# A change to a kernel

A Trainium2 kernel in Tile for eight cores. Each change is traced through the code before it is run; then its result is given, and at the end why.

## The inputs

From the reference program:

~~~python
D_MODEL = 1024
BATCH = 1
SEQ = 2048
DEPTH = 1
CHUNK = 64
HEAD_DIM = 64
CONV_GROUPS = 8
CONV_DIM = CONV_GROUPS * HEAD_DIM
RWKV_HEADS = 8
RWKV_DIM = RWKV_HEADS * HEAD_DIM
MIX_DIM = CONV_DIM + RWKV_DIM
CONV_K = 3
DECAY_RANK = 64
ICLR_RANK = 64
GATE_RANK = 160
D_FF = 2816
RWKV_COLS = 3 * RWKV_DIM + DECAY_RANK + ICLR_RANK + GATE_RANK
IN_COLS = 3 * CONV_DIM + RWKV_COLS
RMS_EPS = 1e-6
GN_EPS = HEAD_DIM * 1e-5
kernel_name = 'hybrid_shortconv_rwkv7_convffn_block'
_drawn_inputs = setup_float32
def setup_float32(seed: int = 0) -> dict:
    key = jax.random.key(0)
    ks = iter(jax.random.split(key, 32))
    nrm = lambda shape, s: jax.random.normal(next(ks), shape, jnp.float32) * s
    L = DEPTH
    return {
        'x': jax.random.normal(next(ks), (BATCH, SEQ, D_MODEL), jnp.float32),
        'pre_mix_g': 1.0 + nrm((L, D_MODEL), 0.02),
        'w_in': nrm((L, D_MODEL, IN_COLS), D_MODEL ** -0.5),
        'conv_a_w': nrm((L, CONV_K, CONV_DIM), 0.5),
        'shift_mu': jax.random.uniform(next(ks), (L, RWKV_COLS), jnp.float32),
        'w0': jax.random.uniform(next(ks), (L, RWKV_DIM), jnp.float32, -6.0, 0.0),
        'w2': nrm((L, DECAY_RANK, RWKV_DIM), 0.1),
        'a0': nrm((L, RWKV_DIM), 0.1),
        'a2': nrm((L, ICLR_RANK, RWKV_DIM), ICLR_RANK ** -0.5),
        'g2': nrm((L, GATE_RANK, RWKV_DIM), GATE_RANK ** -0.5),
        'k_k': 0.85 + nrm((L, RWKV_DIM), 0.02),
        'k_a': 1.0 + nrm((L, RWKV_DIM), 0.02),
        'r_k': nrm((L, RWKV_HEADS, HEAD_DIM), 0.1),
        'lnx_w': 1.0 + nrm((L, RWKV_DIM), 0.02),
        'lnx_b': nrm((L, RWKV_DIM), 0.01),
        'w_out': nrm((L, MIX_DIM, D_MODEL), MIX_DIM ** -0.5),
        'post_mix_g': 1.0 + nrm((L, D_MODEL), 0.02),
        'pre_ffn_g': 1.0 + nrm((L, D_MODEL), 0.02),
        'w_up': nrm((L, D_MODEL, 2 * D_FF), D_MODEL ** -0.5),
        'ffn_conv_w': nrm((L, CONV_K, 2 * D_FF), 0.5),
        'ffn_conv_b': nrm((L, 2 * D_FF), 0.01),
        'w_down': nrm((L, D_FF, D_MODEL), D_FF ** -0.5),
        'post_ffn_g': 1.0 + nrm((L, D_MODEL), 0.02),
    }
def setup_float32(seed=0):
    import zlib
    import numpy as np
    out = dict(_drawn_inputs(seed))
    spreads = {}
    factors = {'w2': 3.252,
     'a0': 3.448,
     'k_k': 15.791,
     'k_a': 5.65,
     'lnx_w': 6.178,
     'lnx_b': 29.639,
     'post_mix_g': 3.467,
     'pre_ffn_g': 3.44,
     'ffn_conv_b': 5.976,
     'post_ffn_g': 17.191}
    for name, (base, spread) in spreads.items():
        noise = np.random.default_rng([zlib.crc32(name.encode()), seed]).standard_normal(out[name].shape)
        drawn = base * np.exp(spread * noise) if base else spread * noise
        out[name] = __import__('jax').numpy.asarray(drawn.astype(out[name].dtype))
    for name, factor in factors.items():
        out[name] = (out[name] * factor).astype(out[name].dtype)
    return out
def setup_inputs():
    return {k: jnp.asarray(v).astype(jnp.bfloat16) for k, v in setup_float32(0).items()}
~~~

## The kernel

This version passes the check below. Parts that the changes do not touch are left out, as marked.

~~~python
import numpy as np
import ml_dtypes
import concourse.bass as bass
from concourse import mybir
from concourse.replica_groups import get_cc_xor_peer_info
BF = mybir.dt.bfloat16
F32 = mybir.dt.float32
ACT = mybir.ActivationFunctionType
ALU = mybir.AluOpType
NCORE = 8
TOK = 256
NIN = 260
NM = 258
LN2 = 0.6931471805599453
def input_shard_spec():
    return {}
C_ID, C_IST, C_CST, C_BON, C_MA, C_MR, C_MP, C_SC, C_ONE, C_END = (
    0, 128, 192, 256, 384, 448, 512, 576, 832, 960)
def _consts():
    c = np.zeros((128, C_END), np.float32)
    c[:, C_ID:C_ID + 128] = np.eye(128)
    i64 = np.eye(64)
# ... lines 23 to 34 left out
def _pidtab():
    tb = np.zeros((8, 128, 17), np.float32)
    for p in range(8):
        tb[p, :, 0] = float(p > 0)
        tb[p, :, 1 + p] = 1.0
        if p > 0:
            tb[p, :, 9 + p - 1] = 1.0
    return tb.reshape(8 * 128, 17)
def kernel(tc, ins, outs):
    nc = tc.nc
    out = outs[0]
    V, S, G, P = nc.vector, nc.scalar, nc.gpsimd, nc.tensor
    cst_d = nc.inline_tensor(_consts(), name="cst_tab")
    pid_d = nc.inline_tensor(_pidtab(), name="pid_tab")
    def mm(o, l, r, start=True, stop=True):
        return P.matmul(o, l, r, start=start, stop=stop, skip_group_check=True)
    def bc(ap, n):
        return ap.unsqueeze(2).to_broadcast(list(ap.shape) + [n])
# ... lines 53 to 55 left out
    wpool = es.enter_context(tc.sbuf_pool(name="wpool", bufs=8))
    mid = contextlib.ExitStack()
    psA = mid.enter_context(tc.psum_pool(name="psA", bufs=1))
    A = mid.enter_context(tc.sbuf_pool(name="A", bufs=1))
# ... lines 60 to 64 left out
    x_tm = [A0.tile([128, 1024], BF, name=f"x_tm{i}") for i in range(2)]
    x_h = A0.tile([4, 1024], BF, name="x_h")
    pm = pers.tile([128, 17], F32, name="pm")
    cst = pers.tile([128, C_END], BF, name="cst")
    par1 = pers.tile([128, 128], BF, name="par1")
    par = pers.tile([128, 128], BF, name="par")
# ... lines 71 to 84 left out
    w2p = pers.tile([128, 512], BF, name="w2p")
    a2p = pers.tile([128, 512], BF, name="a2p")
    g2a = pers.tile([128, 512], BF, name="g2a")
    g2b = pers.tile([32, 512], BF, name="g2b")
    V.memset(w2p[64:128, :], 0.0)
    V.memset(a2p[0:64, :], 0.0)
    def prow(eng, t, base, row, name, src, n):
        eng.dma_start(out=t[row:row + n, :], in_=src.rearrange("(n p) -> n p", p=128))
        off[name] = base + row
# ... lines 94 to 103 left out
    def wload(src, shape, pool=wpool, tag="w", bufs=8):
        t = pool.tile([128, 4096], BF, name="wslot", tag=tag, bufs=bufs)
        n = shape[0] * shape[1]
        v = t[:, 0:n].rearrange("p (a b) -> p a b", b=shape[1])
        nc.sync.dma_start(out=v, in_=src)
        return v
    w_in = ins["w_in"][0].rearrange("(k p) c -> p k c", p=128)
    WL = wload(w_in[:, :, 3072:3360], (8, 288))
    nc.sync.dma_start(out=w2p[0:64, :], in_=ins["w2"][0])
    nc.sync.dma_start(out=a2p[64:128, :], in_=ins["a2"][0])
    Wk = wload(w_in[:, :, 2048:2560], (8, 512))
    Wr = wload(w_in[:, :, 1536:2048], (8, 512))
    Wv = wload(w_in[:, :, 2560:3072], (8, 512))
    nc.sync.dma_start(out=g2a[:], in_=ins["g2"][0, 0:128, :])
    nc.sync.dma_start(out=g2b[:], in_=ins["g2"][0, 128:160, :])
    wgate = []
    def late(src):
        t = wpool.tile([128, 4096], BF, name="wslot", tag="w", bufs=8)
        v = t[:].rearrange("p (a b) -> p a b", b=512)
        wgate.append((v, src))
        return v
    WgB = late(w_in[:, :, 0:512])
    WhA = late(w_in[:, :, 1024:1536])
    WgC = late(w_in[:, :, 512:1024])
    w_o = ins["w_out"][0].rearrange("(k p) c -> p k c", p=128)
    WO = [late(w_o[:, :, i * 512:(i + 1) * 512]) for i in range(2)]
# ... lines 130 to 134 left out
    pf = pers.tile([128, 80], F32, name="pf")
    pd = pers.tile([128, 64], F32, name="pd")
    fc = pers.tile([128, 176], F32, name="fc")
    xT = pers.tile([128, 8, NM], BF, name="xT")
    yT = pers.tile([128, 8, NM], BF, name="yT")
    every = pers.tile([128, 8, 528], BF, name="every")
    mine = pers.tile([128, 528], BF, name="mine")
    ohI = pers.tile([128, 16, 64], BF, name="ohI")
    def PF(name, i):
        return pf[:, off[name] + i:off[name] + i + 1]
    def pm_tile(name="mmp"):
        return psA.tile([128, 512], F32, name=name, tag="ps", bufs=8)
    def pw_tile(name="wkp"):
        return psA.tile([128, 512], F32, name=name, tag="ps", bufs=8)
    xnT = A.tile([128, 8, NIN], BF, name="xnT")
    rkb = A.tile([128, 4, 128], BF, name="rkb")
    sqs = A0.tile([128, 1024], BF, name="sqs")
    xn = [A0.tile([128, 1024], BF, name=f"xn{i}") for i in range(2)]
    xm = A0.tile([4, 1024], BF, name="xm")
    eps_r = pers.tile([128, 1], F32, name="eps_r")
    V.memset(eps_r[:], 1e-6)
    def AF(*args, **kw):
        with tc.issue_after(first.ins):
            return S.activation(*args, **kw)
    pt = psA.tile([128, 32], BF, name="pt", tag="ps", bufs=8)
    P.transpose(pt[:], par1[0:32, :], ident[0:32, 0:32])
    V.tensor_copy(pf[:, 0:32], pt[:])
    mu0 = off["mu"]
    V.tensor_scalar(xm[:], x_h[:], pm[0:4, 0:1], None, ALU.mult)
    tph = psA.tile([128, 8, 4], BF, name="tph", tag="ps", bufs=8)
    for k in range(8):
        P.transpose(tph[:, k, :], xm[:, k * 128:(k + 1) * 128], ident[0:4, 0:4])
    xhT = A0.tile([128, 8, 4], F32, name="xhT")
    V.tensor_copy(xhT[:], tph[:])
    xhq = A0.tile([128, 8, 4], BF, name="xhq")
# ... lines 170 to 173 left out
    rh = A0.tile([128, 8], F32, name="rh")
    with tc.manual_schedule(engines={mybir.EngineType.Activation}):
        for i in range(2):
            s1 = A0.tile([128, 4], F32, name=f"s1_{i}")
            AF(sqs[:], x_tm[i][:], ACT.Square, scale=1.0 / 32, accum_out=s1[:, 0:1])
            AF(s1[:, 1:2], s1[:, 0:1], ACT.Ln, bias=eps_r[:])
            AF(s1[:, 2:3], s1[:, 1:2], ACT.Exp, scale=-0.5)
            V.tensor_scalar(xn[i][:], x_tm[i][:], s1[:, 2:3], None, ALU.mult)
        AF(rh[:, 0:4], psh[:, 0:4], ACT.Ln, scale=1.0 / 1024, bias=eps_r[:])
        rmsx = AF(rh[:, 4:8], rh[:, 0:4], ACT.Exp, scale=-0.5)
        tload = S.preload_act_table_set("sigmoid_and_others")
    V.tensor_copy(xT[:, :, 0:2], xhT[:, :, 2:4])
    V.tensor_tensor(xhT[:], xhT[:], bc(pf[:, 0:8], 4), ALU.mult)
    V.tensor_tensor(xnT[:, :, 0:4], xhT[:], rh[:, 4:8].unsqueeze(1).to_broadcast([128, 8, 4]), ALU.mult)
    V.tensor_scalar(pd[:, 0:15], pf[:, mu0:mu0 + 15], -1.0, 1.0, ALU.mult, ALU.add)
    def xT_part(i):
        for hf in range(2):
            tp = psA.tile([128, 4, 128], BF, name="tp", tag="ps", bufs=8)
            for k in range(4):
                kk_ = hf * 4 + k
                P.transpose(tp[:, k, :], x_tm[i][:, kk_ * 128:(kk_ + 1) * 128], ident)
            V.tensor_copy(xT[:, hf * 4:hf * 4 + 4, 2 + i * 128:130 + i * 128], tp[:])
    def xnT_part(i):
        for hf in range(2):
            tp = psA.tile([128, 4, 128], BF, name="tp", tag="ps", bufs=8)
            for k in range(4):
                kk_ = hf * 4 + k
                P.transpose(tp[:, k, :], xn[i][:, kk_ * 128:(kk_ + 1) * 128], ident)
            V.tensor_tensor(xnT[:, hf * 4:hf * 4 + 4, 4 + i * 128:132 + i * 128], tp[:],
                            bc(pf[:, hf * 4:hf * 4 + 4], 128), ALU.mult)
    xnT_part(0)
    xnT_part(1)
# ... lines 206 to 209 left out
    A1 = e1.enter_context(tc.sbuf_pool(name="A1", bufs=1, reuse_waits="tile"))
    def proj(w, c0, n):
        ps = pm_tile()
        for k in range(8):
            last = mm(ps[0:n, 0:NIN], w[:, k, c0:c0 + n], xnT[:, k, :], k == 0, k == 7)
        proj.last = last
        return ps
    def shifted(w, c0, n, mi, dst, dve=False):
        ps = proj(w, c0, n)
        t = A1.tile([128, NM], BF, name="sh", tag="sh", bufs=4)
        if dve:
            V.tensor_scalar(t[0:n, :], ps[0:n, 1:1 + NM], pf[0:n, mu0 + mi:mu0 + mi + 1], None, ALU.mult)
        else:
            S.activation(t[0:n, :], ps[0:n, 1:1 + NM], ACT.Copy, scale=pf[0:n, mu0 + mi:mu0 + mi + 1])
        V.scalar_tensor_tensor(dst, ps[0:n, 2:2 + NM], pd[0:n, mi:mi + 1], t[0:n, :], ALU.mult, ALU.add)
    tanhs = []
    def gate_act(fn, o, i_, **kw):
        with tc.issue_after(tload.ins):
            tanhs.append(S.activation(o, i_, fn, **kw))
    manual = contextlib.ExitStack()
    manual.enter_context(tc.manual_schedule(engines={mybir.EngineType.PE}))
    lo = A1.tile([128, NM], BF, name="lo")
    shifted(WL, 0, 128, 12, lo[:])
    gate_mm = proj.last
    gdq = [A1.tile([128, NM], BF, name="gdq0"), A1.tile([32, NM], BF, name="gdq1")]
    shifted(WL, 128, 128, 13, gdq[0][:])
# ... lines 236 to 238 left out
    sz = A1.tile([128, 4, TOK], F32, name="sz")
    sa = A1.tile([128, 4, NM], BF, name="sa")
    g = A.tile([128, 4, NM], BF, name="g")
    for i in range(4):
        ps = pw_tile()
        mm(ps[:, 0:NM], w2p[:, i * 128:(i + 1) * 128], lo[:])
        gate_act(ACT.Sigmoid, sz[:, i, :], ps[:, 2:NM], bias=PF("w0", i))
        ps = pw_tile()
        mm(ps[:, 0:NM], a2p[:, i * 128:(i + 1) * 128], lo[:])
        gate_act(ACT.Sigmoid, sa[:, i, :], ps[:, 0:NM], bias=PF("a0", i))
    for i in range(2):
        gate_act(ACT.Sigmoid, gdq[i][:], gdq[i][:])
    with contextlib.ExitStack() as st_:
        for t_ in tanhs:
            st_.enter_context(tc.issue_after(t_.ins))
        lnexp = S.preload_act_table_set("natural_log_exp_and_others")
    def AE(*args, **kw):
        with tc.issue_after(lnexp.ins):
            return S.activation(*args, **kw)
    kkb = A.tile([128, 4, 128], BF, name="kkb")
    def params2():
        pt = psA.tile([128, 48], BF, name="pt", tag="ps", bufs=8)
        P.transpose(pt[:], par[0:48, :], ident[0:48, 0:48])
        V.tensor_copy(pf[:, 32:80], pt[:])
        V.tensor_tensor(pd[:, 32:36], pf[:, off["kk"]:off["kk"] + 4], pf[:, off["kk"]:off["kk"] + 4], ALU.mult)
        V.tensor_scalar(pd[:, 28:32], pf[:, off["ka"]:off["ka"] + 4], -1.0, 1.0, ALU.mult, ALU.add)
        for i in range(4):
            V.tensor_scalar(kkb[:, i, :], bones, pd[:, 32 + i:33 + i], None, ALU.mult)
    def params3():
        for i in range(4):
            V.tensor_scalar(rkb[:, i, :], bones, PF("rk", i), None, ALU.mult)
    r = A.tile([128, 4, NM], BF, name="r")
    k = A1.tile([128, 4, NM], BF, name="k")
    v = A.tile([128, 4, NM], BF, name="v")
    bbg = A.tile([128, 4, NM], BF, name="bbg")
    gE = A.tile([128, 4, 4], F32, name="gE")
    Yl = A.tile([128, 4, NM], BF, name="Yl")
    Rt = A.tile([128, 4, NM], BF, name="Rt")
    bias_rn = A.tile([128, 1], F32, name="brn")
    V.memset(bias_rn[:], 16 * LN2)
    HP = [dict() for _ in range(4)]
    j4 = lambda ap: ap.rearrange("p (j t) -> p j t", t=64)
    HB = [slice(0, 64), slice(64, 128)]
    def mb(c0, n):
        return cst[:, c0:c0 + n].unsqueeze(1).to_broadcast([128, 4, n])
    def t1(name, dt=BF, n=TOK, bufs=2):
        return A1.tile([128, n], dt, name=name, tag=name, bufs=bufs)
    DEC = 0.60653065971263342
    def proj_k(i):
        shifted(Wk, i * 128, 128, 4 + i, k[:, i, :], i < 2)
    def scan(i):
        c = t1("c", F32)
        V.tensor_tensor_scan(c[:], cst[:, C_SC:C_SC + 256], sz[:, i, :], 0.0, ALU.mult, ALU.add)
        c3 = j4(c[:])
        E1 = A1.tile([128, 4, 65], BF, name=f"E1_{i}")
        G.memset(E1[:, :, 0:1], 1.0)
        E3 = t1("E3", bufs=4)
        AE(E3[:], c[:], ACT.Exp, scale=DEC)
        AE(E1[:, :, 1:65], c3, ACT.Exp, scale=-DEC)
        AE(gE[:, i, :], c3[:, :, 63], ACT.Exp, scale=-DEC)
        dI = A1.tile([128, TOK], BF, name=f"dI{i}")
        gEb = bc(gE[:, i, :], 64)
        G.tensor_tensor(j4(dI[:]), ist.unsqueeze(1).to_broadcast([128, 4, 64]), gEb, ALU.mult)
        HP[i].update(E1=E1, E3=E3, dI=dI, gEb=gEb)
    def ksquare(i):
        ksq = t1("ksq")
        G.tensor_tensor(ksq[:], k[:, i, 2:NM], k[:, i, 2:NM], ALU.mult)
        HP[i]["ksq"] = ksq
    def prep_k(i):
        d = HP[i]
        E1, E3, gEb = d["E1"], d["E3"], d["gEb"]
        ps = pw_tile()
        mm(ps[:, 0:TOK], kkb[:, i, :], d["ksq"][:])
        ln = t1("ln", F32)
        V.tensor_scalar(ln[:], ps[:, 0:TOK], 1e-24, None, ALU.max)
        AE(ln[:], ln[:], ACT.Ln, scale=float(2.0 ** 32))
        rn = t1("rn")
        AE(rn[:], ln[:], ACT.Exp, scale=-0.5, bias=bias_rn[:])
        kn = t1("kn")
        V.scalar_tensor_tensor(kn[:], k[:, i, 2:NM], PF("kk", i), rn[:], ALU.mult, ALU.mult)
        AR = A.tile([128, 4, 2, 64], BF, name=f"AR{i}")
        Bf, Kf, Bg, Kg, kna = t1("Bf", bufs=4), t1("Kf", bufs=4), t1("Bg", bufs=4), t1("Kg", bufs=4), t1("kna")
# ... lines 321 to 323 left out
        k4 = t1("k4", n=NM, bufs=4)
        V.tensor_scalar(k4[:], sa[:, i, :], PF("ka", i), pd[:, 28 + i:29 + i], ALU.mult, ALU.add)
        V.tensor_tensor(k4[:], k4[:], k[:, i, :], ALU.mult)
        V.tensor_tensor(Kf[:], k4[:, 2:NM], E3[:], ALU.mult)
# ... lines 328 to 330 left out
    def prep_r(i):
        d = HP[i]
        shifted(Wr, i * 128, 128, i, r[:, i, :])
        V.tensor_tensor(d["AR"][:, :, 1, :], j4(r[:, i, 2:NM]), d["E1"][:, :, 1:65], ALU.mult)
    def prep_v(i):
        shifted(Wv, i * 128, 128, 8 + i, v[:, i, :])
    def scores(i):
        d = HP[i]
        AR, Bf, Kf = d["AR"], d["Bf"], d["Kf"]
        QTB = A.tile([128, 4, 2, 64], BF, name=f"QTB{i}")
        MM_ = A.tile([128, 4, 2, 64], BF, name=f"MM{i}")
        PP = A1.tile([128, 4, 64], BF, name=f"PP{i}", bufs=2)
        QT = A1.tile([128, 4, 2, 64], BF, name=f"QT{i}", bufs=2)
# ... lines 344 to 354 left out
        V.tensor_tensor(PP[:], s3, mb(C_MP, 64), ALU.mult)
        V.tensor_tensor(QT[:, :, 1, :], QTB[:, :, 0, :], mb(C_IST, 64), ALU.add)
        for j in range(4):
            for b in HB:
# ... lines 359 to 363 left out
    def tokmaj(i):
        d = HP[i]
        AR, Bg, Kg, k4 = d["AR"], d["Bg"], d["Kg"], d["k4"]
        VB = A.tile([128, 2, 4, 64], BF, name=f"VB{i}")
        RX = A.tile([128, 3, 4, 64], BF, name=f"RX{i}")
# ... lines 369 to 384 left out
    def bonus_a(i):
        rk = t1("rkk", n=NM)
        G.tensor_tensor(rk[:], r[:, i, :], HP[i]["k4"][:], ALU.mult)
        HP[i]["rkk"] = rk
    def bonus_b(i):
        ps = pw_tile()
        mm(ps[:, 0:NM], rkb[:, i, :], HP[i]["rkk"][:])
        bb = t1("bb", n=NM)
        V.tensor_tensor(bb[:], ps[:, 0:NM], v[:, i, :], ALU.mult)
        V.tensor_scalar(bb[:], bb[:], PF("lb", i), None, ALU.add)
        G.tensor_tensor(bbg[:, i, :], bb[:], g[:, i, :], ALU.mult)
        G.tensor_scalar(g[:, i, :], g[:, i, :], PF("lw", i), None, ALU.mult)
    def mv(i):
        d = HP[i]
        pv = pw_tile()
        pv3 = pv[:, 0:256].rearrange("p (j c) -> p j c", c=64)
        for j in range(4):
            for b in HB:
                mm(pv3[b, j], d["MM"][b, j, 0, :], d["VB"][b, 0, j, :])
        S.copy(d["RX"][:, 0], pv3)
    def level(i, lev):
        d = HP[i]
        QT, PP = d["QT"], d["PP"]
# ... lines 408 to 412 left out
        if lev == 0:
            QTB = d["QTB"]
# ... lines 415 to 418 left out
            PPn = A1.tile([128, 4, 64], BF, name=f"PP{i}", bufs=2)
            V.tensor_copy(PPn[:], l23)
            S.copy(QT[:, :, 0, :], l13[:, :, 0, :])
            d["PP"] = PPn
            return
        for j in range(4):
            for b in HB:
                if lev < 4:
                    mm(l13[b, j], PP[b, j, :], QT[b, j], True, False)
                else:
                    mm(l13[b, j, 1, :], PP[b, j, :], QT[b, j, 1, :], True, False)
                mm(l13[b, j, 1, :], ist[b, :], QT[b, j, 1, :], False, True)
                if lev < 5:
                    mm(l23[b, j], QT[b, j, 0, :], PP[b, j, :])
        QTn = A1.tile([128, 4, 2, 64], BF, name=f"QT{i}", bufs=2)
        if lev < 4:
            S.copy(QTn[:].rearrange("p j q c -> p (j q c)"), l1[:])
        else:
            (S.copy if i % 2 == 0 else V.tensor_copy)(QTn[:, :, 1, :], l13[:, :, 1, :])
        if lev < 5:
            PPn = A1.tile([128, 4, 64], BF, name=f"PP{i}", bufs=2)
            (V.tensor_copy if lev < 4 or i % 2 == 0 else S.copy)(PPn[:], l23)
            d["PP"] = PPn
        d["QT"] = QTn
    def fin_x(i):
        d = HP[i]
        QT, RX = d["QT"], d["RX"]
        xp = pw_tile()
        xp4 = xp[:].rearrange("p (j q c) -> p j q c", j=4, c=64)
        XW = A.tile([128, 4, 2, 64], BF, name=f"XW{i}")
        for j in range(4):
            for b in HB:
                mm(xp4[b, j], QT[b, j, 1, :], RX[b, 0:2, j, :])
        S.copy(XW[:].rearrange("p j q c -> p (j q c)"), xp[:])
        d["XW"] = XW
    def fin_g(i):
        d = HP[i]
        XW, VB, AR, QTB = d["XW"], d["VB"], d["AR"], d["QTB"]
        gp = pw_tile()
        gp3 = gp[:].rearrange("p (q j c) -> p q j c", q=2, c=64)
        GT = A.tile([128, 4, 64], BF, name=f"GT{i}")
        Re = A.tile([128, 4, 64], BF, name=f"Re{i}")
# ... lines 461 to 467 left out
    fcr = [pers.tile([88, 128], BF, name=f"fcr{i}") for i in range(2)]
    fcw = ins["ffn_conv_w"][0].rearrange("k (n p) -> (k n) p", p=128)
    nc.sync.dma_start(out=fcr[0][:], in_=fcw[0:88, :])
    nc.sync.dma_start(out=fcr[1][0:44, :], in_=fcw[88:132, :])
    nc.sync.dma_start(out=fcr[1][44:88, :], in_=ins["ffn_conv_b"][0].rearrange("(n p) -> n p", p=128))
    gpb = pers.tile([128, 1024], BF, name="gpb")
    nc.sync.dma_start(out=gpb[:], in_=ins["post_ffn_g"][0:1, :].to_broadcast([128, 1024]))
    for v_, src in wgate:
        dma = nc.sync.dma_start(out=v_, in_=src)
        tc.add_manual_dep(dma.ins, gate_mm.ins.name, mybir.DependencyInfo(
            mybir.DependencyClass.Sync, mybir.DependencyReason.DATA), reason="conv weights behind the first projection")
    def gate(i):
        ps = pw_tile()
        mm(ps[:, 0:NM], g2a[:, i * 128:(i + 1) * 128], sgd[0][:], True, False)
        mm(ps[:, 0:NM], g2b[:, i * 128:(i + 1) * 128], sgd[1][:], False, True)
        S.copy(g[:, i, :], ps[:, 0:NM])
# ... lines 484 to 538 left out
    zer = A.tile([128, 512], BF, name="zer")
    V.memset(zer[:], 0.0)
    part = A.tile([128, 8, NM], BF, name="part")
    sqx = part
    for dt in range(8):
        G.tensor_tensor(sqx[:, dt, :], xT[:, dt, :], xT[:, dt, :], ALU.mult)
    cv = {}
    def conv_b(i):
        ps = proj(WgB, i * 128, 128)
        gB = A.tile([128, NIN], BF, name="gB", tag="gB", bufs=2)
        S.copy(gB[:], ps[:, 0:NIN])
        cv["gB"] = gB
    def conv_h(i):
        ps = proj(WhA, i * 128, 128)
        u = A.tile([128, NIN], BF, name="u", tag="u", bufs=2)
        V.tensor_tensor(u[:], ps[:, 0:NIN], cv["gB"][:], ALU.mult)
        t0 = A.tile([128, NM], BF, name="t0", tag="t0", bufs=1)
        t1_ = A.tile([128, NM], BF, name="t1", tag="t1", bufs=1)
        t2 = A.tile([128, NM], BF, name="t2", tag="t2", bufs=1)
        V.tensor_scalar(t0[:], u[:, 0:NM], PF("ca", i), None, ALU.mult)
        V.tensor_scalar(t1_[:], u[:, 1:1 + NM], PF("ca", 4 + i), None, ALU.mult)
        V.tensor_scalar(t2[:], u[:, 2:2 + NM], PF("ca", 8 + i), None, ALU.mult)
        V.tensor_tensor(t1_[:], t1_[:], t2[:], ALU.add)
        V.tensor_tensor(t0[:], t0[:], t1_[:], ALU.add)
        cv["t0"] = t0
    def conv_c(i):
        ps = proj(WgC, i * 128, 128)
        V.tensor_tensor(yT[:, i, :], ps[:, 2:2 + NM], cv["t0"][:], ALU.mult)
    def half_out(dt):
        ps = pm_tile()
        for e in range(4):
            mm(ps[:, 0:NM], WO[dt // 4][:, e, (dt % 4) * 128:(dt % 4 + 1) * 128], yT[:, e, :], e == 0, e == 3)
        S.copy(part[:, dt, :], ps[:, 0:NM])
    fillers = []
# ... lines 573 to 575 left out
    def fill(n):
        for _ in range(min(n, len(fillers))):
            f, i = fillers.pop(0)
            f(i)
# ... lines 580 to 591 left out
    for j in range(4):
        if j < 3:
            Sst[j] = [A.tile([128, 2, 128], BF, name=f"Sst{q}", bufs=3) for q in range(2)]
        prv = Sst.get(j - 1)
        for q in range(2):
            sp = pw_tile()
            sp3 = sp[:, 0:256].rearrange("p (i n) -> p i n", i=2)
            for e in range(2):
                i = 2 * q + e
                d = HP[i]
                for b in HB:
# ... lines 603 to 608 left out
                    elif j < 3:
                        mm(sp3[b, e, 64:128], d["GT"][b, j, :], prv[q][b, e, 64:128])
                    else:
                        mm(sp3[b, e, 64:128], prv[q][b, e, 64:128], d["GT"][b, j, :])
            cp = V.tensor_copy if q == 0 else S.copy
            if j < 3:
                cp(Sst[j][q][:], sp3)
            else:
                cp(mv_[:, 0, 2 * q:2 * q + 2], sp3[:, :, 64:128])
                cp(mv_[:, 1, 2 * q:2 * q + 2], sp3[:, :, 0:64])
        if j < 3:
            fill(1)
    def outputs(op3, j, c0):
        for i in range(4):
            d = HP[i]
            for b in HB:
                mm(op3[b, 0, i], d["XW"][b, j, 0, :], d["QTB"][b, j, 1, c0:], True, False)
                mm(op3[b, 0, i], d["VB"][b, 0, j, :], d["MM"][b, j, 1, c0:], False, j == 0)
                if j > 0:
                    mm(op3[b, 0, i], Sst[j - 1][i // 2][b, i % 2, 0:64], d["Re"][b, j, c0:], False, True)
                    mm(op3[b, 1, i], Sst[j - 1][i // 2][b, i % 2, 64:128], d["Re"][b, j, c0:])
    op = pw_tile()
    op3 = op[:, 0:16].rearrange("p (q i t) -> p q i t", q=2, t=2)
    outputs(op3, 3, 62)
    V.tensor_copy(mh[:, 1], op3[:, 0])
    V.tensor_copy(mh[:, 0], op3[:, 1])
    with tc.collective(replica_groups=[list(range(8))], shared_outs=[every[:]], sems=1) as cc:
        (recv,) = cc.sems
        inc = cc.remote_dma_broadcast_einops(every[:], mine[:], remote_sem=recv, repeat="R p f -> S p R f")
        cc.wait_inc(recv, inc, acquire=[every[:]])
    for j in range(4):
        op = pw_tile()
# ... lines 641 to 643 left out
        if j == 0:
            for i in range(4):
                G.tensor_copy(Rt[:, i, 2:66], HP[i]["Re"][:, 0, :])
        else:
            S.copy(Rt[:, :, 2 + j * 64:66 + j * 64], op3[:, 1])
    S0 = A.tile([128, NM], F32, name="S0")
    ps0 = pm_tile()
    for dt in range(8):
        mm(ps0[:, 0:NM], ones, sqx[:, dt, :], dt == 0, dt == 7)
    S.copy(S0[:], ps0[:, 0:NM])
    fill(len(fillers) - 9)
    for i in range(2):
        pt2 = psA.tile([128, 128], BF, name="pt2", tag="ps", bufs=8)
# ... lines 657 to 659 left out
    e2 = contextlib.ExitStack()
    A2 = e2.enter_context(tc.sbuf_pool(name="A2", bufs=1, reuse_waits="tile"))
    eps_gn = A2.tile([128, 1], F32, name="eps_gn")
    V.memset(eps_gn[:], 64e-5)
    hal = A2.tile([128, 16], F32, name="hal")
    hb = A2.tile([128, 16], BF, name="hb")
    hm = A2.tile([128, 8, 16], F32, name="hm")
# ... lines 667 to 670 left out
    def select(n, Sc):
        for q in range(2):
            for b in HB:
                mm(sel[b, 128 * q:128 * q + 128], ohI[b, 1 + n, :], Sc[q][b], False, False)
                if n < 6:
                    mm(sel[b, 256 + 128 * q:384 + 128 * q], ohI[b, 9 + n, :], Sc[q][b], False, False)
    for n in range(1, 7):
        Sx = [A2.tile([128, 2, 64], BF, name=f"Sx{q}", bufs=3) for q in range(2)]
        for q in range(2):
# ... lines 680 to 683 left out
            for e in range(2):
                for b in HB:
                    mm(p3[b, e], ev[b, n, 0, 2 * q + e, :], Sc[q][b, e, :], False, True)
            (V.tensor_copy if q == 0 else S.copy)(Sx[q][:], p3)
        select(n - 1, Sc)
        fill(1)
        Sc = [t[:] for t in Sx]
    V.tensor_tensor(hm[:], every[:, :, 512:528], bc(pm[:, 9:17], 16), ALU.mult)
    V.tensor_reduce(hal[:], hm[:].rearrange("p r c -> p c r"), mybir.AxisListType.X, ALU.add)
    V.tensor_copy(hb[:], hal[:])
    V.tensor_copy(Yl[:, :, 0:2], hb[:, 8:16].rearrange("p (i c) -> p i c", c=2))
    select(6, Sc)
    SS = A2.tile([128, 2, 4, 64], BF, name="SS")
# ... lines 697 to 700 left out
    for i in range(4):
        ps = pw_tile()
# ... lines 703 to 706 left out
        ysq = A2.tile([128, NM], BF, name="ysq", tag="ysq", bufs=4)
        S.activation(ysq[:], ps[:, 0:NM], ACT.Square)
        yc = A2.tile([128, NM], BF, name="yc", tag="yc", bufs=4)
        V.tensor_tensor(yc[:], ps[:, 0:NM], g[:, i, :], ALU.mult)
        ycs.append(yc)
        ysqs.append(ysq)
    fill(len(fillers))
    for i in range(4):
# ... lines 715 to 717 left out
        lnv = A2.tile([128, NM], F32, name="lnv", tag="lnv", bufs=4)
        AE(lnv[:], ps2[:, 0:NM], ACT.Ln, scale=1.0 / 64, bias=eps_gn[:])
        rs = A2.tile([128, NM], BF, name="rs", tag="rs", bufs=4)
        AE(rs[:], lnv[:], ACT.Exp, scale=-0.5)
        V.tensor_tensor(yc[:], yc[:], rs[:], ALU.mult)
        V.tensor_tensor(yT[:, 4 + i, :], yc[:], bbg[:, i, :], ALU.add)
    m_ = A2.tile([128, 8, NM], BF, name="m_")
    evf = every[:].rearrange("p r f -> p (r f)")
    h = evf[:, 0:8 * NM].rearrange("p (k c) -> p k c", c=NM)
    hn = evf[:, 8 * NM:16 * NM].rearrange("p (k c) -> p k c", c=NM)
    sums = [pw_tile(f"sum{e}") for e in range(3)]
    owp = {}
    def outp(dt, es_):
        if dt not in owp:
            owp[dt] = pm_tile()
            mm(owp[dt][:, 0:NM], ident, part[:, dt, :], True, False)
        for e in es_:
            mm(owp[dt][:, 0:NM], WO[dt // 4][:, 4 + e, (dt % 4) * 128:(dt % 4 + 1) * 128], yT[:, 4 + e, :], False, e == 3)
    sq_t = {}
    def evac(dt):
        ps = owp.pop(dt)
        sq1 = A2.tile([128, NM], BF, name="sq1", bufs=3)
        sq2 = A2.tile([128, NM], BF, name="sq2", bufs=3)
        xm_ = A2.tile([128, NM], BF, name="xmm", bufs=3)
        S.activation(sq1[:], ps[:, 0:NM], ACT.Square)
        V.tensor_scalar(m_[:, dt, :], ps[:, 0:NM], PF("post", dt), None, ALU.mult)
        S.activation(sq2[:], m_[:, dt, :], ACT.Square)
        V.tensor_tensor(xm_[:], m_[:, dt, :], xT[:, dt, :], ALU.mult)
        sq_t[dt] = (sq1, sq2, xm_)
    def sumup(dt):
        for e in range(3):
            mm(sums[e][:, 0:NM], ones, sq_t[dt][e][:], dt == 0, dt == 7)
    for e in range(3):
        outp(0, [e])
# ... lines 752 to 759 left out
        sumup(dt - 2)
    sumup(6)
    sumup(7)
    def rstd(src, name):
        lnm = A2.tile([128, NM], F32, name="lnm" + name)
        AE(lnm[:], src, ACT.Ln, scale=1.0 / 1024, bias=eps_r[:])
        rr = A2.tile([128, NM], BF, name="rr" + name)
        return rr, AE(rr[:], lnm[:], ACT.Exp, scale=-0.5)
    r1, _ = rstd(sums[0][:, 0:NM], "a")
    w_ = A2.tile([128, NM], F32, name="ssw")
    V.tensor_tensor(w_[:], sums[1][:, 0:NM], r1[:], ALU.mult)
    V.scalar_tensor_tensor(w_[:], sums[2][:, 0:NM], 2.0, w_[:], ALU.mult, ALU.add)
    V.tensor_tensor(w_[:], w_[:], r1[:], ALU.mult)
    V.tensor_tensor(w_[:], w_[:], S0[:], ALU.add)
    V.tensor_scalar(w_[:], w_[:], 0.0, None, ALU.max)
    r2, last = rstd(w_[:], "b")
    with tc.issue_after(last.ins):
        S.preload_act_table(ACT.Gelu_apprx_tanh)
    V.tensor_scalar(r2[:, 0:2], r2[:, 0:2], pm[:, 0:1], None, ALU.mult)
    hps = []
    for dt in range(8):
        E_ = G if dt >= 6 else V
        t = A2.tile([128, NM], BF, name="t", tag="t", bufs=3)
        E_.tensor_tensor(t[:], m_[:, dt, :], r1[:], ALU.mult)
        E_.tensor_tensor(h[:, dt, :], t[:], xT[:, dt, :], ALU.add)
        hp_ = A2.tile([128, NM], BF, name="hp", tag="hp", bufs=8)
        S.activation(hp_[:], h[:, dt, :], ACT.Copy, scale=PF("pref", dt))
        hps.append(hp_)
    for dt in range(8):
        V.tensor_tensor(hn[:, dt, :], hps[dt][:], r2[:], ALU.mult)
    e2.close()
    mid.close()
    w_up = ins["w_up"][0].rearrange("(k p) c -> p k c", p=128)
    w_dn = ins["w_down"][0].rearrange("(k p) c -> p k c", p=128)
    psB = es.enter_context(tc.psum_pool(name="psB", bufs=1, reuse_waits="tile"))
    B = es.enter_context(tc.sbuf_pool(name="B", bufs=1, reuse_waits="tile"))
    htm = B.tile([128, 2, 1024], BF, name="htm")
    gact = B.tile([128, 22, TOK], BF, name="gact")
    def conv(ps, fi):
        t0 = B.tile([128, TOK], F32, name="c0", tag="c0", bufs=4)
        S.activation(t0[:], ps[:, 2:NM], ACT.Identity, scale=fc[:, 88 + fi:89 + fi], bias=fc[:, 132 + fi:133 + fi])
        t1 = B.tile([128, TOK], F32, name="c1", tag="c1", bufs=4)
        V.scalar_tensor_tensor(t1[:], ps[:, 1:257], fc[:, 44 + fi:45 + fi], t0[:], ALU.mult, ALU.add)
        t2 = B.tile([128, TOK], BF, name="c2", tag="c2", bufs=6)
        V.scalar_tensor_tensor(t2[:], ps[:, 0:256], fc[:, fi:fi + 1], t1[:], ALU.mult, ALU.add)
        return t2
    WUg = {}
    WUu = {}
    DN = {}
    for q in range(6):
        n = 512 if q < 5 else 256
        WUg[q] = wload(w_up[:, :, q * 512:q * 512 + n], (8, n))
        WUu[q] = wload(w_up[:, :, 2816 + q * 512:2816 + q * 512 + n], (8, n))
    for q in range(6):
        n = 4 if q < 5 else 2
        DN[q] = wload(w_dn[:, q * 4:q * 4 + n, :], (n, 1024), B, f"dn{q}", 1)
    def upmm(w, c0):
        ps = psB.tile([128, 512], F32, name="up", tag="up", bufs=4)
        for kq in range(8):
            mm(ps[:, 0:NM], w[:, kq, c0:c0 + 128], hn[:, kq, :], kq == 0, kq == 7)
        return ps
    for fi in range(22):
        q, c0 = fi // 4, (fi % 4) * 128
        pg = upmm(WUg[q], c0)
        tg = conv(pg, fi)
        pu = upmm(WUu[q], c0)
        tu = conv(pu, 22 + fi)
        gl = B.tile([128, TOK], BF, name="gl", tag="gl", bufs=3)
        S.activation(gl[:], tg[:], ACT.Gelu_apprx_tanh)
        G.tensor_tensor(gact[:, fi, :], gl[:], tu[:], ALU.mult)
        if fi in (4, 6):
            i = (fi - 4) // 2
            tp = psB.tile([128, 8, 128], BF, name="tpb", tag="dn", bufs=2)
            for kq in range(8):
                P.transpose(tp[:, kq, :], h[:, kq, 2 + i * 128:130 + i * 128], ident)
            S.copy(htm[:, i, :].rearrange("p (k c) -> p k c", c=128), tp[:])
    negb = B.tile([128, 1], F32, name="negb")
    G.memset(negb[:], -0.5)
    fe = [wpool.tile([128, 4096], BF, name="fe", tag="w")[:].rearrange("p (r c) -> p r c", r=8) for _ in range(4)]
    for f_ in fe:
        V.memset(f_[:, 1:8, :], 0.0)
    oo = [B.tile([128, 512], BF, name=f"oo{q}") for q in range(4)]
    outv = out[0].rearrange("(r q p) c -> q p r c", q=2, p=128)
    with tc.collective(replica_groups=[list(range(8))], shared_outs=fe, sems=4) as cc:
        for i in range(2):
            pd_ = psB.tile([128, 1024], F32, name="dn", tag="dn", bufs=2)
            def down(hf, kq):
                mm(pd_[:, hf * 512:hf * 512 + 512], gact[:, kq, i * 128:(i + 1) * 128],
                   DN[kq // 4][:, kq % 4, hf * 512:hf * 512 + 512], kq == 0, kq == 21)
            if i == 0:
                for hf in range(2):
                    for kq in range(20):
                        down(hf, kq)
            for hf in range(2):
                for kq in range(20 if i == 0 else 0, 22):
                    down(hf, kq)
            junk = B.tile([128, 1024], BF, name="junk", tag="junk", bufs=2)
            sx = B.tile([128, 6], F32, name="sx", tag="sx", bufs=2)
            yg = B.tile([128, 1024], BF, name="yg", tag="yg", bufs=2)
            hs = [slice(0, 512), slice(512, 1024)]
            for hf in range(2):
                S.activation(junk[:, hs[hf]], pd_[:, hs[hf]], ACT.Square,
                             scale=1.0 / 32, accum_out=sx[:, hf:hf + 1])
                V.tensor_tensor(yg[:, hs[hf]], pd_[:, hs[hf]], gpb[:, hs[hf]], ALU.mult)
                if hf == 0:
                    V.tensor_scalar(sx[:, 3:4], sx[:, 0:1], 1e-6, None, ALU.add)
            V.tensor_tensor(sx[:, 2:3], sx[:, 1:2], sx[:, 3:4], ALU.add)
            G.tensor_tensor(sx[:, 4:5], sx[:, 2:3], negb[:], ALU.pow)
            V.scalar_tensor_tensor(oo[2 * i][:], yg[:, hs[0]], sx[:, 4:5], htm[:, i, hs[0]], ALU.mult, ALU.add)
            t = B.tile([128, 512], BF, name="ot", tag="ot", bufs=2)
            S.activation(t[:], yg[:, hs[1]], ACT.Copy, scale=sx[:, 4:5])
            V.tensor_tensor(oo[2 * i + 1][:], t[:], htm[:, i, hs[1]], ALU.add)
            for hf in range(2):
                q = 2 * i + hf
                for arm in tc.SwitchCoreId([mybir.EngineType.Pool], n=128):
                    r_ = arm.logical % 8
                    base = arm.logical - r_
                    if r_:
                        to = get_cc_xor_peer_info(arm.logical, r_)
                        cc.remote_dma(fe[q][:, r_, :], oo[q][:], remote_sem=cc.sems[q], pid=to.peer_pid,
                                      routing_id=to.peer_routing_id, dma_engine_mask=to.peer_dma_mask)
                    else:
                        total = sum(bin(get_cc_xor_peer_info(base + e, e).peer_dma_mask).count("1") for e in range(1, 8))
                        if q == 0:
                            cc.wait_entry_barrier(synchronizes=fe)
                        cc.wait_inc(cc.sems[q], total, acquire=[fe[q]])
    for q in range(4):
        i, cs = q // 2, slice((q % 2) * 512, (q % 2) * 512 + 512)
        nc.sync.dma_start(out=outv[i][:, 0, cs], in_=oo[q][:])
        nc.sync.dma_start(out=outv[i][:, 1:8, cs], in_=fe[q][:, 1:8, :])
    manual.close()
    es.close()
~~~

## The check

Each version is built for the chip and then run in the instruction-level simulator with its race detector on. The run must end, and the outputs must be finite and agree with the reference within bounds. A version can fail by a data race, a semaphore race, a deadlock, NaN or inf, wrong values, a read of memory that it has not written, or a refusal by the build. The simulator fills memory that was never written with NaN and refuses most reads of bytes that still belong to an earlier tile. Tile gives a tile its slot at its first write; tiles of one tag take their slots in the order in which the code first writes them, while other ready work may be reordered; a deadlock over slots is found when the kernel is built. The race detector takes semaphore waits and drains, with what follows from them, as order. Queue order serves between TensorE's matmuls and transposes, except in the row-tile case below; on another engine it does not order a compute instruction's write after an earlier compute instruction's read, whatever the distance. It also counts as data races, when nothing orders them, two engines on one PSUM bank and 32-partition quadrant, reads included; two matmuls from different row tiles of one tiling mode into one bank and quadrant; and two Pool instructions in which different Q7 cores both read or both write the same 16 partitions, the cores being counted from each operand's start partition. A wait on an engine's compute instruction covers its earlier compute instructions. Most reads of SBUF or PSUM bytes last written under another tensor's name are refused, padding included.

## Change 1, to the kernel above

~~~diff
--- before.py
+++ after.py
@@ -721,7 +721,22 @@
         AE(rs[:], lnv[:], ACT.Exp, scale=-0.5)
         V.tensor_tensor(yc[:], yc[:], rs[:], ALU.mult)
         V.tensor_tensor(yT[:, 4 + i, :], yc[:], bbg[:, i, :], ALU.add)
-    m_ = A2.tile([128, 8, NM], BF, name="m_")
+    m_ = wpool.tile([128, 4096], BF, name="m_", tag="w")[:, 0:8 * NM].rearrange("p (k c) -> p k c", c=NM)
+    w_up = ins["w_up"][0].rearrange("(k p) c -> p k c", p=128)
+    WUg = {}
+    WUu = {}
+    def upload(q, d, o):
+        n = 512 if q < 5 else 256
+        d[q] = wload(w_up[:, :, o + q * 512:o + q * 512 + n], (8, n))
+    for q in range(2):
+        upload(q, WUg, 0)
+        upload(q, WUu, 2816)
+    mp = A2.tile([128, 8, NM], BF, name="mp")
+    prefx = A2.tile([128, 8, NM], BF, name="prefx")
+    for dt in range(8):
+        V.tensor_scalar(prefx[:, dt, :], xT[:, dt, :], PF("pref", dt), None, ALU.mult)
+    r1, r2 = yT[:, 4, :], yT[:, 5, :]
+    us = [yT[:, i, :] for i in range(4)]
     evf = every[:].rearrange("p r f -> p (r f)")
     h = evf[:, 0:8 * NM].rearrange("p (k c) -> p k c", c=NM)
     hn = evf[:, 8 * NM:16 * NM].rearrange("p (k c) -> p k c", c=NM)
@@ -743,6 +758,7 @@
         V.tensor_scalar(m_[:, dt, :], ps[:, 0:NM], PF("post", dt), None, ALU.mult)
         S.activation(sq2[:], m_[:, dt, :], ACT.Square)
         V.tensor_tensor(xm_[:], m_[:, dt, :], xT[:, dt, :], ALU.mult)
+        V.tensor_scalar(mp[:, dt, :], m_[:, dt, :], PF("pref", dt), None, ALU.mult)
         sq_t[dt] = (sq1, sq2, xm_)
     def sumup(dt):
         for e in range(3):
@@ -760,36 +776,48 @@
         sumup(dt - 2)
     sumup(6)
     sumup(7)
-    def rstd(src, name):
+    def rstd(src, name, rr):
         lnm = A2.tile([128, NM], F32, name="lnm" + name)
         AE(lnm[:], src, ACT.Ln, scale=1.0 / 1024, bias=eps_r[:])
-        rr = A2.tile([128, NM], BF, name="rr" + name)
-        return rr, AE(rr[:], lnm[:], ACT.Exp, scale=-0.5)
-    r1, _ = rstd(sums[0][:, 0:NM], "a")
+        return AE(rr, lnm[:], ACT.Exp, scale=-0.5)
+    def upmm_(ps, w, c0, src, k):
+        mm(ps[:, 0:NM], w[:, k, c0:c0 + 128], src, k == 0, k == 7)
+    rstd(sums[0][:, 0:NM], "a", r1)
+    first4 = [pm_tile() for _ in range(4)]
     w_ = A2.tile([128, NM], F32, name="ssw")
-    V.tensor_tensor(w_[:], sums[1][:, 0:NM], r1[:], ALU.mult)
-    V.scalar_tensor_tensor(w_[:], sums[2][:, 0:NM], 2.0, w_[:], ALU.mult, ALU.add)
-    V.tensor_tensor(w_[:], w_[:], r1[:], ALU.mult)
+    hps = {}
+    def hpre(dt, E_):
+        t = A2.tile([128, NM], BF, name="t", tag="t", bufs=3)
+        E_.tensor_tensor(t[:], mp[:, dt, :], r1, ALU.mult)
+        hp_ = A2.tile([128, NM], BF, name="hp", tag="hp", bufs=8)
+        E_.tensor_tensor(hp_[:], t[:], prefx[:, dt, :], ALU.add)
+        hps[dt] = hp_
+    hpre(6, G)
+    hpre(7, G)
+    for dt in range(8):
+        if dt < 6:
+            hpre(dt, V)
+        if dt == 2:
+            V.tensor_tensor(w_[:], sums[1][:, 0:NM], r1, ALU.mult)
+        if dt == 4:
+            V.scalar_tensor_tensor(w_[:], sums[2][:, 0:NM], 2.0, w_[:], ALU.mult, ALU.add)
+        for e in range(4):
+            upmm_(first4[e], (WUg, WUu)[e % 2][0], (e // 2) * 128, hps[dt][:], dt)
+    V.tensor_tensor(w_[:], w_[:], r1, ALU.mult)
     V.tensor_tensor(w_[:], w_[:], S0[:], ALU.add)
     V.tensor_scalar(w_[:], w_[:], 0.0, None, ALU.max)
-    r2, last = rstd(w_[:], "b")
+    last = rstd(w_[:], "b", r2)
     with tc.issue_after(last.ins):
         S.preload_act_table(ACT.Gelu_apprx_tanh)
     V.tensor_scalar(r2[:, 0:2], r2[:, 0:2], pm[:, 0:1], None, ALU.mult)
-    hps = []
-    for dt in range(8):
-        E_ = G if dt >= 6 else V
-        t = A2.tile([128, NM], BF, name="t", tag="t", bufs=3)
-        E_.tensor_tensor(t[:], m_[:, dt, :], r1[:], ALU.mult)
-        E_.tensor_tensor(h[:, dt, :], t[:], xT[:, dt, :], ALU.add)
-        hp_ = A2.tile([128, NM], BF, name="hp", tag="hp", bufs=8)
-        S.activation(hp_[:], h[:, dt, :], ACT.Copy, scale=PF("pref", dt))
-        hps.append(hp_)
-    for dt in range(8):
-        V.tensor_tensor(hn[:, dt, :], hps[dt][:], r2[:], ALU.mult)
+    for dt in (6, 7):
+        G.tensor_tensor(hn[:, dt, :], hps[dt][:], r2, ALU.mult)
+    for dt in range(6):
+        V.tensor_tensor(hn[:, dt, :], hps[dt][:], r2, ALU.mult)
+    for e in range(4):
+        V.tensor_tensor(us[e], first4[e][:, 0:NM], r2, ALU.mult)
     e2.close()
     mid.close()
-    w_up = ins["w_up"][0].rearrange("(k p) c -> p k c", p=128)
     w_dn = ins["w_down"][0].rearrange("(k p) c -> p k c", p=128)
     psB = es.enter_context(tc.psum_pool(name="psB", bufs=1, reuse_waits="tile"))
     B = es.enter_context(tc.sbuf_pool(name="B", bufs=1, reuse_waits="tile"))
@@ -803,33 +831,39 @@
         t2 = B.tile([128, TOK], BF, name="c2", tag="c2", bufs=6)
         V.scalar_tensor_tensor(t2[:], ps[:, 0:256], fc[:, fi:fi + 1], t1[:], ALU.mult, ALU.add)
         return t2
-    WUg = {}
-    WUu = {}
     DN = {}
-    for q in range(6):
-        n = 512 if q < 5 else 256
-        WUg[q] = wload(w_up[:, :, q * 512:q * 512 + n], (8, n))
-        WUu[q] = wload(w_up[:, :, 2816 + q * 512:2816 + q * 512 + n], (8, n))
+    upload(2, WUg, 0)
+    upload(2, WUu, 2816)
+    upload(3, WUg, 0)
     for q in range(6):
         n = 4 if q < 5 else 2
         DN[q] = wload(w_dn[:, q * 4:q * 4 + n, :], (n, 1024), B, f"dn{q}", 1)
     def upmm(w, c0):
-        ps = psB.tile([128, 512], F32, name="up", tag="up", bufs=4)
+        ps = psB.tile([128, 512], F32, name="up", tag="up", bufs=8)
         for kq in range(8):
             mm(ps[:, 0:NM], w[:, kq, c0:c0 + 128], hn[:, kq, :], kq == 0, kq == 7)
         return ps
     for fi in range(22):
         q, c0 = fi // 4, (fi % 4) * 128
-        pg = upmm(WUg[q], c0)
+        pg = upmm(WUg[q], c0) if fi > 1 else us[2 * fi]
         tg = conv(pg, fi)
-        pu = upmm(WUu[q], c0)
+        pu = upmm(WUu[q], c0) if fi > 1 else us[2 * fi + 1]
         tu = conv(pu, 22 + fi)
         gl = B.tile([128, TOK], BF, name="gl", tag="gl", bufs=3)
         S.activation(gl[:], tg[:], ACT.Gelu_apprx_tanh)
         G.tensor_tensor(gact[:, fi, :], gl[:], tu[:], ALU.mult)
-        if fi in (4, 6):
-            i = (fi - 4) // 2
-            tp = psB.tile([128, 8, 128], BF, name="tpb", tag="dn", bufs=2)
+        if fi < 8:
+            t = B.tile([128, NM], BF, name="hr", tag="hr", bufs=2)
+            G.tensor_tensor(t[:], m_[:, fi, :], r1, ALU.mult)
+            G.tensor_tensor(h[:, fi, :], t[:], xT[:, fi, :], ALU.add)
+        if fi == 7:
+            upload(3, WUu, 2816)
+            for q in (4, 5):
+                upload(q, WUg, 0)
+                upload(q, WUu, 2816)
+        if fi in (13, 15):
+            i = (fi - 13) // 2
+            tp = psB.tile([128, 8, 128], BF, name="tpb", tag="up", bufs=8)
             for kq in range(8):
                 P.transpose(tp[:, kq, :], h[:, kq, 2 + i * 128:130 + i * 128], ident)
             S.copy(htm[:, i, :].rearrange("p (k c) -> p k c", c=128), tp[:])
@@ -837,15 +871,15 @@
     G.memset(negb[:], -0.5)
     fe = [wpool.tile([128, 4096], BF, name="fe", tag="w")[:].rearrange("p (r c) -> p r c", r=8) for _ in range(4)]
     for f_ in fe:
-        V.memset(f_[:, 1:8, :], 0.0)
+        G.memset(f_[:, 1:8, :], 0.0)
     oo = [B.tile([128, 512], BF, name=f"oo{q}") for q in range(4)]
     outv = out[0].rearrange("(r q p) c -> q p r c", q=2, p=128)
+    hs = [slice(0, 512), slice(512, 1024)]
     with tc.collective(replica_groups=[list(range(8))], shared_outs=fe, sems=4) as cc:
         for i in range(2):
-            pd_ = psB.tile([128, 1024], F32, name="dn", tag="dn", bufs=2)
+            pd_ = [psB.tile([128, 512], F32, name="dn", tag="up", bufs=8) for _ in range(2)]
             def down(hf, kq):
-                mm(pd_[:, hf * 512:hf * 512 + 512], gact[:, kq, i * 128:(i + 1) * 128],
-                   DN[kq // 4][:, kq % 4, hf * 512:hf * 512 + 512], kq == 0, kq == 21)
+                mm(pd_[hf][:], gact[:, kq, i * 128:(i + 1) * 128], DN[kq // 4][:, kq % 4, hs[hf]], kq == 0, kq == 21)
             if i == 0:
                 for hf in range(2):
                     for kq in range(20):
@@ -853,39 +887,38 @@
             for hf in range(2):
                 for kq in range(20 if i == 0 else 0, 22):
                     down(hf, kq)
-            junk = B.tile([128, 1024], BF, name="junk", tag="junk", bufs=2)
+            junk = B.tile([128, 1024], BF, name="junk", tag="junk", bufs=1)
             sx = B.tile([128, 6], F32, name="sx", tag="sx", bufs=2)
             yg = B.tile([128, 1024], BF, name="yg", tag="yg", bufs=2)
-            hs = [slice(0, 512), slice(512, 1024)]
             for hf in range(2):
-                S.activation(junk[:, hs[hf]], pd_[:, hs[hf]], ACT.Square,
-                             scale=1.0 / 32, accum_out=sx[:, hf:hf + 1])
-                V.tensor_tensor(yg[:, hs[hf]], pd_[:, hs[hf]], gpb[:, hs[hf]], ALU.mult)
+                S.activation(junk[:, hs[hf]], pd_[hf][:], ACT.Square, scale=1.0 / 32, accum_out=sx[:, hf:hf + 1])
                 if hf == 0:
+                    V.tensor_tensor(yg[:, hs[hf]], pd_[hf][:], gpb[:, hs[hf]], ALU.mult)
                     V.tensor_scalar(sx[:, 3:4], sx[:, 0:1], 1e-6, None, ALU.add)
             V.tensor_tensor(sx[:, 2:3], sx[:, 1:2], sx[:, 3:4], ALU.add)
             G.tensor_tensor(sx[:, 4:5], sx[:, 2:3], negb[:], ALU.pow)
+            V.tensor_tensor(yg[:, hs[1]], pd_[1][:], gpb[:, hs[1]], ALU.mult)
             V.scalar_tensor_tensor(oo[2 * i][:], yg[:, hs[0]], sx[:, 4:5], htm[:, i, hs[0]], ALU.mult, ALU.add)
             t = B.tile([128, 512], BF, name="ot", tag="ot", bufs=2)
             S.activation(t[:], yg[:, hs[1]], ACT.Copy, scale=sx[:, 4:5])
             V.tensor_tensor(oo[2 * i + 1][:], t[:], htm[:, i, hs[1]], ALU.add)
-            for hf in range(2):
-                q = 2 * i + hf
-                for arm in tc.SwitchCoreId([mybir.EngineType.Pool], n=128):
-                    r_ = arm.logical % 8
-                    base = arm.logical - r_
-                    if r_:
-                        to = get_cc_xor_peer_info(arm.logical, r_)
+            for arm in tc.SwitchCoreId([mybir.EngineType.Pool, mybir.EngineType.SP], n=128):
+                r_ = arm.logical % 8
+                base = arm.logical - r_
+                if r_:
+                    to = get_cc_xor_peer_info(arm.logical, r_)
+                    for q in (2 * i, 2 * i + 1):
                         cc.remote_dma(fe[q][:, r_, :], oo[q][:], remote_sem=cc.sems[q], pid=to.peer_pid,
                                       routing_id=to.peer_routing_id, dma_engine_mask=to.peer_dma_mask)
-                    else:
-                        total = sum(bin(get_cc_xor_peer_info(base + e, e).peer_dma_mask).count("1") for e in range(1, 8))
-                        if q == 0:
-                            cc.wait_entry_barrier(synchronizes=fe)
+                else:
+                    total = sum(bin(get_cc_xor_peer_info(base + e, e).peer_dma_mask).count("1") for e in range(1, 8))
+                    if i == 0:
+                        cc.wait_entry_barrier(synchronizes=fe)
+                    for q in (2 * i, 2 * i + 1):
                         cc.wait_inc(cc.sems[q], total, acquire=[fe[q]])
-    for q in range(4):
-        i, cs = q // 2, slice((q % 2) * 512, (q % 2) * 512 + 512)
-        nc.sync.dma_start(out=outv[i][:, 0, cs], in_=oo[q][:])
-        nc.sync.dma_start(out=outv[i][:, 1:8, cs], in_=fe[q][:, 1:8, :])
+                    for q in (2 * i, 2 * i + 1):
+                        nc.sync.dma_start(out=outv[i][:, 0, hs[q % 2]], in_=oo[q][:])
+                    for q in (2 * i, 2 * i + 1):
+                        nc.sync.dma_start(out=outv[i][:, 1:8, hs[q % 2]], in_=fe[q][:, 1:8, :])
     manual.close()
     es.close()
~~~

### Trace

1. The hunks in order.
- m_ moves from `A2` to `wpool` tag "w"; `w_up`, `WUg`, `WUu` and four uploads move forward; `mp` and `prefx` are new in `A2`; `r1`, `r2`, `us` become views of `yT`.
- evac also writes `mp`.
- rstd takes its destination; `first4` takes four "ps" banks; `hpre` builds `hps`; `hn` is split over Pool and Vector; `us` is written.
- Uploads are spread; "up" goes to 8 buffers; trips 0 and 1 read `us`; `h` is formed in the fi loop; `tpb` moves to tag "up" at fi 13 and 15.
- fe is cleared on Pool; `pd_` becomes two one-bank tiles; `junk` drops to one buffer; yg's second half is reordered.
- The switch covers Pool and SP, both q per trip; the output DMAs move into the root arm.

2. Are the eight "w" slots enough? First writes in code order: WL, Wk, Wr, Wv, WgB, WhA, WgC, WO0, WO1, that is 9, with WO1 in the slot WL left. The DMAs for g0, u0, g1, u1 are written before `V.tensor_scalar(m_[:, dt, :], ...)`, so m_ is 14th. Slots left by Wk, Wr, Wv serve three uploads; u1 and m_ need two of WgB, WhA, WgC, whose last readers are fillers emptied by `fill(len(fillers))`. During outp the live tiles are WO0, WO1, g0, u0, g1, u1, m_: seven. g2, u2, g3 then take the free slot and those of WO0 and WO1, released by outp's matmuls, which wait for none of these loads. Eight live.

3. The later "w" tiles: u3, g4, u4, g5, u5 are written in code at fi 7. The slots released by then are g0 and u0 (last use fi 3), g1 and u1 (fi 7), and m_ (last read `G.tensor_tensor(t[:], m_[:, fi, :], r1, ...)` at fi 7, above the uploads). Five for five. u3 is first used at fi 12. The four fe tiles follow g2, u2 (fi 11) and g3, u3 (fi 15). SP has the DN loads ahead of u3, and those need only earlier scopes to finish. No cycle appears. Rebinding q at fi 7 is harmless: the next trip sets it again.

4. Do the `yT` views destroy live data? yT[:,4] and yT[:,5] are read by outp. r1 is written from sums[0], complete only after sumup(7), after evac(7), after the last outp. r2 comes later still. yT[:,0:4] is read by half_out, a filler; `us` is written after r2. Tile orders these write-after-read pairs by its tracked accesses. The name stays yT throughout, and yT lives in `pers`, so reads after `mid.close()` are sound. m_ is in `wpool`, xT in `pers`, h in `every`. The A2 tiles mp, prefx and hps have their last reads before `e2.close()`.

5. Is the arithmetic equal? hps = m·pref·r1 + x·pref, the old pref·(m·r1 + x). first4 sums W over hps, and r2 is one value per token on every partition, since sums come from `ones`; multiplying afterwards is the same product. The mask on r2[:,0:2] precedes both hn and us. Indices: e=0 is g columns 0, e=1 u columns 0, e=2 g columns 128, e=3 u columns 128; trip 0 reads us[0], us[1], trip 1 us[2], us[3]. conv's slices 2:258, 1:257 and 0:256 fit a 258-wide view. us is rounded once to BF, like hn elsewhere.

6. Is w_ unchanged? sums[1]·r1 at dt 2, plus 2·sums[2] at dt 4, then times r1 and plus S0 after the loop. Tracked dependencies keep it. Each instruction has at most one PSUM input, within the Trainium skill's limit of one PSUM tensor input for VectorE.

7. PSUM in `psA`: three sums plus four first4 make seven of eight banks; owp tiles are released by evac before rstd. Each first4 tile is a separate bank, so its start at dt 0 clears only its own bits, as the Trainium skill's PSUM page states for a zero region. Interleaving four groups is therefore safe. At dt 0 the Vector work needs r1 only; hps 6 and 7 come from Pool. No wait on first4 blocks a producer of hps.

8. The "t" and "hp" rings: eight hp tiles, eight buffers, read by matmuls and hn. t has three: dt 6, 7, 0, then dt 1 reuses whichever of these is free after its add. Pool's two adds need no Vector result beyond mp and prefx, already emitted.

9. `psB`: "up" [128,512] F32 is 2048 B, "tpb" 8·128·2 = 2048 B, "dn" 2048 B; eight banks in all. At the end pd_ for i=0 and i=1 use four. Could matmul groups in pd_ share a bank? Each hf has its own, start at kq 0, stop at 21; the 20-then-2 split for i=0 leaves flags intact.

10. h: fi 0 to 7 write all eight dt before the transposes at 13 and 15. hn occupies columns 2064 to 4128 of `every` and h 0 to 2064, so the late h writes miss hn. Two trips read r1 and two write hr with two buffers; t is rotated by Tile.

11. Space: A2 gains mp and prefx (8256 B) and loses m_ and two rr (5160 B), 3096 B net; the total cannot be formed. The printed A1 tiles, which precede it at the same depth, run well above the A2 list. B gains hr 1032 B and loses 2048 B of junk.

12. Pool operands: hpre, hn, h and the memset all touch SBUF from partition 0, so each Q7 core keeps its own partitions. The fe clear covers rows 1 to 7, exactly the rows read later.

13. Final tail: yg's second half is written before `t` reads it. ACT's square and Vector's product on one pd_ bank are serialized by bank tracking. With junk at one buffer, trip 1's ACT write follows trip 0's; nothing reads junk, and slot release carries the dependency.

14. The switch. Each sender issues both q into its own row r_ with cc.sems[q]; each semaphore still receives `total` from seven peers and is waited on once. The entry barrier is still met once, at i 0. Does SP read fe before it lands? `cc.wait_inc(cc.sems[q], total, acquire=[fe[q]])` stands above the DMA in the same arm; acquire makes fe[q] an access that the DMA depends on, and SP is now named in the switch's engine list. Both waits precede both fe DMAs.

15. Do the other cores matter, having no output DMA? Before, they wrote zeros into rows 1 to 7, which could not agree with the reference; only the root's rows can be what is compared. The root writes rows 0 and 1 to 7 for both i and both halves: all 2048 tokens. oo is read by remote_dma and by SP, never rewritten.

16. No fault was found. The riskiest new access is the SP read of fe inside the arm, closed by the acquire on the wait; next is m_ in the weight ring, closed by the release at fi 7 ahead of the five uploads. The forecast is a pass, with residual doubt over cross-engine order inside the switch.

Verdict before the run: it passes the check (chance of passing: 77 in 100).

### Result

The version passed the check.

## Why change 1 passed

A near version deadlocked:

~~~text
concourse.bass_interp.DeadlockException: Deadlock detected!
Tile wslot_2639 (needed by I-2640, InstDMACopy from kernel.py::108) is waiting for a slot of tag 'w' of pool 'wpool' (bufs=8); all of that tag's slots are held by wslot_160, wslot_161, wslot_2627, wslot_2629, wslot_2631, wslot_2633, wslot_2635, wslot_2637.
If the tiles on a line above must be live at the same time, raise bufs= for their tag or give some of them another tag.
Core 0, ins I-2642, InstDMACopy from kernel.py::108 deadlocked waiting for instruction I-2640, InstDMACopy from kernel.py::108 to start in instruction I-2642
[cut]
~~~

From that version to this one:

~~~diff
--- before.py
+++ after.py
@@ -726,8 +726,10 @@
     WUg = {}
     WUu = {}
-    for q in range(6):
+    def upload(q, d, o):
         n = 512 if q < 5 else 256
-        WUg[q] = wload(w_up[:, :, q * 512:q * 512 + n], (8, n))
-        WUu[q] = wload(w_up[:, :, 2816 + q * 512:2816 + q * 512 + n], (8, n))
+        d[q] = wload(w_up[:, :, o + q * 512:o + q * 512 + n], (8, n))
+    for q in range(2):
+        upload(q, WUg, 0)
+        upload(q, WUu, 2816)
     mp = A2.tile([128, 8, NM], BF, name="mp")
     prefx = A2.tile([128, 8, NM], BF, name="prefx")
@@ -831,4 +833,7 @@
         return t2
     DN = {}
+    upload(2, WUg, 0)
+    upload(2, WUu, 2816)
+    upload(3, WUg, 0)
     for q in range(6):
         n = 4 if q < 5 else 2
@@ -848,8 +853,13 @@
         S.activation(gl[:], tg[:], ACT.Gelu_apprx_tanh)
         G.tensor_tensor(gact[:, fi, :], gl[:], tu[:], ALU.mult)
-        if 2 <= fi < 10:
+        if fi < 8:
             t = B.tile([128, NM], BF, name="hr", tag="hr", bufs=2)
-            G.tensor_tensor(t[:], m_[:, fi - 2, :], r1, ALU.mult)
-            G.tensor_tensor(h[:, fi - 2, :], t[:], xT[:, fi - 2, :], ALU.add)
+            G.tensor_tensor(t[:], m_[:, fi, :], r1, ALU.mult)
+            G.tensor_tensor(h[:, fi, :], t[:], xT[:, fi, :], ALU.add)
+        if fi == 7:
+            upload(3, WUu, 2816)
+            for q in (4, 5):
+                upload(q, WUg, 0)
+                upload(q, WUu, 2816)
         if fi in (13, 15):
             i = (fi - 13) // 2
~~~

The weight ring was the place most likely to break. `m_` now shares tag "w" (eight slots) with the `w_up` tiles, and a tag's tiles get slots in the order of their first writes. `m_` is first written in `evac`.

The near version wrote all twelve uploads ahead of it. Its message lists wslot_160 and wslot_161, likely `WO[0]` and `WO[1]`, plus six uploads holding all eight slots, while wslot_2639, likely `WUg[3]`, waits; I-2642, likely the next upload, waits for I-2640. Even with both WO slots freed, only eight of thirteen tiles fit. Further slots need readers of the first uploads, and those need `hps`, hence `mp`, hence `m_`, the thirteenth. The cycle is certain.

Here `for q in range(2):` places only four uploads before `m_`: with `m_` itself and both WO tiles that makes seven live. `upload(2, WUg, 0)`, `upload(2, WUu, 2816)` and `upload(3, WUg, 0)` then fit as WO retires. The last five stand under `if fi == 7:`, after the last reads of `WUg[0]`, `WUu[0]`, `WUg[1]`, `WUu[1]` and `m_`: five slots for five tiles. Reading `m_` at `fi < 8` instead of `2 <= fi < 10` puts its last read ahead of them. The rule comes from the check's slot order and the message.

On a chip. No chip run of this version is shown, and a pass in the simulator leaves that open.

The trace in hindsight. The forecast was right. Steps 2 and 3 decided it: they count `m_` as 14th on the tag, seven live tiles during `outp`, then five releases for five uploads, and those numbers recount correctly.

Step 10 is false: "Two trips read r1 and two write hr". `if fi < 8:` makes it eight trips that read `r1` and write `hr`, over two buffers.

Steps 4 and 7 lean on the left-out lines between `outp(0, [e])` and `sumup(dt - 2)`. Step 11's remark on A1 and step 15's on what is compared are inferences. The pass settles, for the simulator, the doubt in step 16 over order inside the switch, and the space doubt of step 11.

To carry over. When a working tile moves into a ring shared with prefetched weights, count the ring's first writes in code order and check that no load written ahead of that tile needs a slot whose release depends on the tile itself.
